# A change to a kernel

A Trainium2 kernel in raw Bass. Each change is traced through the code before it is run; then its result is given, and at the end why.

## The inputs

From the reference program:

~~~python
D_MODEL = 1024
BATCH = 1
SEQ = 256
DEPTH = 2
HEAD_DIM = 64
BRANCH_WIDTH = D_MODEL
N_BRANCH = 3
SSM_INNER = BRANCH_WIDTH
SSM_HEAD_DIM = 64
SSM_HEADS = SSM_INNER // SSM_HEAD_DIM
SSM_GROUPS = 4
SSM_HEADS_PER_GROUP = SSM_HEADS // SSM_GROUPS
SSM_STATE = 128
SSM_CONV_DIM = SSM_INNER + 2 * SSM_GROUPS * SSM_STATE
CONV_WIDTH = 4
SSD_CHUNK = 128
SWA_HEADS = BRANCH_WIDTH // HEAD_DIM
SWA_KV_HEADS = 4
SWA_GROUP = SWA_HEADS // SWA_KV_HEADS
SWA_WINDOW = 128
SWA_BLOCK = 128
FOX_HEADS = BRANCH_WIDTH // HEAD_DIM
FOX_BLOCK = 128
ROPE_THETA = 10000.0
NORM_EPS = 1e-6
IN_SIZES = (SSM_CONV_DIM, SSM_INNER, SSM_HEADS,
            SWA_HEADS * HEAD_DIM, SWA_KV_HEADS * HEAD_DIM, SWA_KV_HEADS * HEAD_DIM, BRANCH_WIDTH,
            FOX_HEADS * HEAD_DIM, FOX_HEADS * HEAD_DIM, FOX_HEADS * HEAD_DIM, FOX_HEADS, BRANCH_WIDTH,
            N_BRANCH * D_MODEL)
N_IN = sum(IN_SIZES)
DEPTH_2 = 1
MEM_LEN = 256
SSM_WIDTH = 512
SSM_GROUP = 16
SSM_STATE_2 = 64
def setup_inputs(seed=0):
    out = dict(first_inputs(seed))
    for name, value in second_inputs(seed + 1).items():
        if name != "x":
            out[name + "_2"] = value
    return out
def setup_inputs(seed=0):
    import zlib
    import numpy as np
    out = dict(_drawn_inputs(seed))
    spreads = {}
    factors = {'sinks': 3.731,
     'g_mem_2': 8.0,
     'lam_re_2': 64.0,
     'log_dt_2': 173.504,
     'c_im_2': 28.816,
     'g_q_2': 26.126,
     'g_k_2': 35.378,
     'g_qm_2': 6.594,
     'g_km_2': 7.961,
     'b_group_2': 52.976,
     'b_expert_2': 36.951,
     'lam_im_2': 8.0,
     'b_re_2': 8.0,
     'b_im_2': 8.0,
     'c_re_2': 8.0,
     'w_glu_2': 4.385,
     'g_ffn_2': 6.909}
    for name, (base, spread) in spreads.items():
        noise = np.random.default_rng([zlib.crc32(name.encode()), seed]).standard_normal(out[name].shape)
        drawn = base * np.exp(spread * noise) if base else spread * noise
        out[name] = __import__('jax').numpy.asarray(drawn.astype(out[name].dtype))
    for name, factor in factors.items():
        out[name] = (out[name] * factor).astype(out[name].dtype)
    return out
~~~

## The kernel

This version passes the check below. Parts that the changes do not touch are left out, as marked.

~~~python
from contextlib import ExitStack
from dataclasses import dataclass
import itertools
import numpy as np
import concourse.bass as bass
from concourse import mybir
F32 = mybir.dt.float32
F32R = mybir.dt.float32r
BF16 = mybir.dt.bfloat16
I32 = mybir.dt.int32
ALU = mybir.AluOpType
ACT = mybir.ActivationFunctionType
AX = mybir.AxisListType.X
ADD, SUB, MUL, MAX, MIN = ALU.add, ALU.subtract, ALU.mult, ALU.max, ALU.min
P = 128
D = 1024
S = 256
T = S // P
# ... lines 19 to 26 left out
PK = 2
CH = 512
# ... lines 29 to 43 left out
EXP, FF = 32, 512
NGRP, EPG = 4, 8
BLOCK_RANK = [0, 0, 1, 1, 2, 3, 4, 5, 6, 2] + list(range(7, EXP))
BLOCK_SKIP = [0, P, 0, P, 0, 0, 0, 0, 0, P] + [0] * (EXP - 7)
BLOCKS = len(BLOCK_RANK)
PAIRED = [min(S, 2 * S // (r + 1)) - skip <= P // 2 for r, skip in zip(BLOCK_RANK, BLOCK_SKIP)]
SLOTS = 2 * S
SLOT_QUARTERS = SLOTS // 256
LAST_START = [SLOTS - (P // 2 if paired else P) for paired in PAIRED]
UNITS_OF = 12
N_UNITS = UNITS_OF * BLOCKS
# ... lines 55 to 69 left out
    for _ in range(head):
# ... lines 71 to 77 left out
    for _ in main:
        pass
def run(steps):
    for _ in steps:
# ... lines 82 to 85 left out
        for _ in range(pieces):
            next(main)
    for _ in main:
        pass
def idle(n):
    for _ in range(n):
# ... lines 92 to 97 left out
    def __call__(self, sem, by=1):
        self.n[sem.name] = self.n.get(sem.name, 0) + by
        return self.n[sem.name]
class Own:
    def __init__(self, engine, sem):
        self.engine, self.sem, self.n = engine, sem, {}
        self.last = None
    def did(self, inst, sem=None, value=None):
        sem = self.sem if sem is None else sem
        if value is None:
            value = self.n.get(sem.name, 0) + 1
        self.n[sem.name] = value
        inst.then_inc(sem, 1)
        self.last = (sem, value)
    def prev(self):
        sem, value = self.last
        self.engine.wait_ge(sem, value)
class Banks:
    def __init__(self, slots):
        self.slots, self.at = slots, 0
    def turn(self):
        self.at += 1
        return self.slots[(self.at - 1) % len(self.slots)]
# ... lines 121 to 152 left out
def build(nc, d, out):
    ctx = ExitStack()
    with ctx:
        starts = {}
        def sb(name, cols, dt=F32):
            starts[name] = -(-nc.sbuf_base // 32) * 32
            return ctx.enter_context(nc.sbuf_tensor(name, [P, cols], dt))
        def over_tile(name, cols, tile, skip=0, dt=F32R):
            return nc.alloc_sbuf_tensor_at(name, [P, cols], dt, offset=starts[tile] + 4 * skip)
        def sem(name):
            return ctx.enter_context(nc.semaphore(name))
        own_act, own_dve, own_pool = sem("act"), sem("dve"), sem("pool")
        in_ident, in_consts, in_cols, in_rows, in_mem, in_pos = (sem("in_" + n) for n in ("ident", "consts", "cols", "rows", "mem", "pos"))
        in_x = [sem(f"in_x{i}") for i in range(2)]
        in_rows2, in_final, in_glu, in_router, stored = (sem(n) for n in ("in_rows2", "in_final", "in_glu", "in_router", "stored"))
# ... lines 168 to 173 left out
        full = [sem(f"full{i}") for i in range(8)]
        drained = [sem(f"drained{i}") for i in range(8)]
# ... lines 176 to 186 left out
        turns_made, turned_abs, table_made = sem("turns_made"), sem("turned_abs"), sem("table_made")
        quarter_scaled, quarter_used, x_final = sem("quarter_scaled"), sem("quarter_used"), sem("x_final")
        in_moe = [sem(f"in_moe{i}") for i in range(6)]
        m_hi, m_lo, m_used = sem("m_hi_made"), sem("m_lo_made"), sem("m_used")
# ... lines 191 to 196 stand in the diff
        small_cols = sb("small_cols", d["cols"].shape[1])
        x_t = sb("x", T * D)
        h_hi, h_lo = sb("h_hi", KD * S, F32R), sb("h_lo", KD * S, F32R)
        y_hi, y_lo = sb("y_hi", KD * S, F32R), sb("y_lo", KD * S, F32R)
        merged = sb("merged", T * D)
        R = [sb(f"r{i}", T * D) for i in range(11)]
# ... lines 203 to 208 left out
        scratch = [sb(f"scratch{i}", CH) for i in range(4)]
# ... lines 210 to 214 left out
        bank_all = ctx.enter_context(nc.psum_tensor("bank", [P, 8 * CH], F32))
        banks = [bank_all[:, i * CH:(i + 1) * CH] for i in range(8)]
        ident, upto, ones_gt = consts[:, 0:128], consts[:, 128:256], consts[:, 256:512]
# ... lines 218 to 225 left out
        x3, m3 = tok(x_t[:, :]), tok(merged[:, :])
# ... lines 227 to 266 left out
        top1, top2, hot1, hot2, tot, key_1, key_2 = stat(T), stat(T), stat(T * EPG), stat(T * EPG), stat(T), stat(T), stat(T)
# ... lines 268 to 433 left out
        ht = [tok(over_tile(f"ht_{n}", T * D, f"r{2 + i}")[:, :]) for i, n in enumerate(("hi", "lo"))]
        xs = tuple(by_k(over_tile(f"xs_{n}", KD * SLOTS, f"r{4 + 2 * j}")[:, :], KD) for j, n in enumerate(("hi", "lo")))
# ... lines 436 to 443 left out
        hid = [R[1][:, i * FF:(i + 1) * FF] for i in range(2)]
        def apart(ap, k):
            return ap.rearrange("p (c k) -> p k c", k=k)
        hid_t = [(over_tile(f"hid_hi{i}", FF, "r1", D + i * FF), over_tile(f"hid_lo{i}", FF, "r0", i * FF)) for i in range(2)]
# ... lines 448 to 453 stand in the diff
        y_out = [merged[:, i * D:(i + 1) * D] for i in range(2)]
        slots = over_tile("slots", T * SLOTS, "scratch0")[:, :].rearrange("p (t s) -> p t s", t=T)
        router = by_k(R[1][:, 0:KD * (NGRP + EXP)], KD)
        gain_row = R[1][:, D:2 * D]
# ... lines 458 to 466 left out
        position = bias_rows[1][:, 240:244]
        start_f, before, beyond = (bias_rows[1][:, 248 + 36 * i:248 + 36 * i + BLOCKS] for i in range(3))
        key_col, rank_col, count_col, offset_col = (bias_rows[1][0:EXP, 460 + i:461 + i] for i in range(4))
        expert_i = bias_rows[1][:, 464:464 + BLOCKS].bitcast(I32)
        offset_all, count_all = (bias_rows[0][:, c:c + BLOCKS] for c in (304, 172))
# ... lines 472 to 477 left out
        counting = consts[:, CH:2 * CH]
# ... lines 479 to 481 left out
        def halves(n):
            hi, lo = w_halves[n % 4]
            _, cols, k = pieces[n]
            return tuple(a[:, 0:k * cols].rearrange("p (k n) -> p k n", k=k) for a in (hi, lo))
        def raw_of(n):
            c = (n % 6) * PK * CH
            _, cols, k = pieces[n]
            return w_raw[:, c:c + k * cols].rearrange("p (k n) -> p k n", k=k)
        acc, used_at, last_pv = {}, {}, {}
# ... lines 491 to 500 left out
        def tensor_program(e):
# ... lines 502 to 505 left out
            def take(ring, key):
                b = ring.turn()
                uses[b] += 1
                if uses[b] > 1:
                    e.wait_ge(drained[b], uses[b] - 1)
                acc[key] = (b, uses[b])
                return b, banks[b]
            def await_drained(key):
                b, n = acc[key]
                e.wait_ge(drained[b], n)
            def transposes(key, blocks, width=4, first=0):
                for g, b0 in enumerate(range(0, len(blocks), width), first):
# ... lines 518 to 520 left out
                    done.then_inc(full[b], 1)
# ... lines 522 to 562 left out
            def dense(chunks):
                for c in chunks:
# ... lines 565 to 569 left out
                    if c.out == "turned":
# ... lines 571 to 574 left out
                        done.then_inc(full[b], 1)
# ... lines 576 to 578 left out
                    if c.whole:
                        mine = []
                        for i in range(T * c.n_k // PK):
# ... lines 582 to 592 left out
                            if k0 + PK == c.n_k:
                                done.then_inc(full[b], 1)
# ... lines 595 to 608 left out
                    for k0 in range(0, c.n_k, c.pk):
# ... lines 610 to 614 left out
                        ends = k0 + PK == c.n_k
                        for t, (b, bank) in enumerate(got):
# ... lines 617 to 620 left out
                            if ends:
                                done.then_inc(full[b], 1)
# ... lines 623 to 627 left out
            def attention(tag, units, heads, dv, keys_of, products, rest, v_of, p_buf, pT_buf):
                per_bank = min(CH // dv, heads)
                filled = {}
                for i in range(len(units) + 2):
                    if i < len(units):
# ... lines 633 to 635 left out
                        last = [products(h0 + j, t, got[j][1][:, 0:keys], not rest) for j in range(2)]
                        for added in rest:
                            last = [added(h0 + j, t, got[j][1][:, 0:keys]) for j in range(2)]
# ... lines 639 to 808 left out
            def sparse():
# ... lines 810 to 814 left out
                for t in range(T):
                    for par in range(2):
# ... lines 817 to 820 left out
                        done.then_inc(full[b], 1)
# ... lines 822 to 841 left out
            def ssm():
# ... lines 843 to 845 left out
                def inputs(u):
                    k, j2 = divmod(u, 2)
                    e.wait_ge(in_b[k % 2], 32 * (k // 2 + 1))
                    for w in range(2):
# ... lines 850 to 852 left out
                        done.then_inc(full[b], 1)
                def outputs(k):
# ... lines 855 to 861 left out
                    done.then_inc(full[b], 1)
# ... lines 863 to 875 left out
                for k in range(0, 4, 2):
# ... lines 877 to 880 left out
                    done.then_inc(full[b], 1)
# ... lines 882 to 886 left out
            def route_quarter(q):
# ... lines 888 to 894 left out
                if q == 3:
                    done.then_inc(full[b], 1)
# ... lines 897 to 907 left out
            def moe():
                gate_up, down, turned, chosen_banks, misc = Banks([0, 1]), Banks([2, 3]), Banks([4]), Banks([5, 6]), Banks([7])
# ... lines 910 to 921 left out
                e.matmul(bank[0:EXP, 3 * EXP:3 * EXP + 1], m1, ones_bf[:, 0:1], start=False, stop=True).then_inc(full[b], 1)
                e.wait_ge(order_in, 4)
                b, bank = take(turned, ("order",))
                e.matmul(bank[:, 0:EXP + 3 * BLOCKS], ones[0:EXP, :], order_cols, start=True, stop=True).then_inc(full[b], 1)
                def select(q, f, ring=chosen_banks):
# ... lines 927 to 932 left out
                    done.then_inc(full[b], 1)
                def turn_hidden(x):
                    await_drained(("up", x))
                    b, bank = take(turned, ("gate_t" if PAIRED[x] else "hid", x))
                    if PAIRED[x]:
                        await_drained(("gate", x))
                        for j, rows_of in enumerate((gate_rows[x % 2], up_rows[x % 2])):
                            if j:
                                done.then_inc(full[b], 1)
                                b, bank = take(chosen_banks, ("up_t", x))
                            for k in range(4):
                                done = e.transpose(bank[:, k * P:(k + 1) * P], rows_of[:, k * P:(k + 1) * P], ident)
                    else:
                        for k in range(4):
                            done = e.transpose(bank[:, k * P:(k + 1) * P], hid[x % 2][:, k * P:(k + 1) * P], ident)
                    done.then_inc(full[b], 1)
                e.wait_ge(slots_ready, 1)
                e.wait_ge(ht_hi_made, 2 * T)
                early = Banks([5, 6, 2, 3, 4, 0, 1])
                for n, f in enumerate(FIRST_FILLS):
                    if n == 2:
                        e.wait_ge(ht_lo_made, 2 * T)
                    select(0, f, early)
                for x in range(BLOCKS + 1):
                    for i in range(units_in(x)):
# ... lines 958 to 963 stand in the diff
                            for f in range(2 * i, 2 * i + 2):
                                await_drained(("xs", 0, f))
                        if 0 < x < BLOCKS and i == 0:
                            e.wait_ge(window_hi, x)
                            e.wait_ge(window_lo, x)
                        if i == units_in(x) - 4 and x:
                            await_drained(("up_t" if PAIRED[x - 1] else "hid", x - 1))
                            got = [take(down, ("down", x - 1, n)) for n in range(2)]
                        if whole_unit(u):
# ... lines 973 to 975 left out
                            for n, (b, bank) in enumerate(got):
                                done = e.matmul(bank[0:P // 2, :], hid_whole[(x - 1) % 2][:, k * P // 2:(k + 1) * P // 2],
                                                raw[:, n * CH:(n + 1) * CH], start=k == 0, stop=k == 3)
                        else:
                            e.wait_ge(m_lo, halved_before[u] + 1)
                            hi, lo = unit_halves(halved_before[u])
                            if x < BLOCKS and i < 8:
                                for j in range(2):
                                    k, cols = 2 * (i % 4) + j, slice(j * FF, (j + 1) * FF)
                                    if PAIRED[x]:
                                        both_halves = windows[x % 2][0][:, k, :]
                                        e.matmul(bank_up[:, :], both_halves, hi[:, cols], start=k == 0, stop=False)
                                        done = e.matmul(bank_up[:, :], both_halves, lo[:, cols], start=False, stop=k == KD - 1)
                                    else:
                                        done = product(bank_up[:, :], tuple(a[:, k, :] for a in stationary(x)), (hi[:, cols], lo[:, cols]), k == 0, k == KD - 1)
                            else:
                                k = i % 4
                                for n, (b, bank) in enumerate(got):
# ... lines 994 to 1000 left out
                                                   (hi[:, n * CH:(n + 1) * CH], lo[:, n * CH:(n + 1) * CH]), k == 0, k == 3)
                        done.then_inc(m_used, 1)
                        if i in fill_steps(x):
                            f = 2 * x + fill_steps(x).index(i)
# ... lines 1005 to 1010 stand in the diff
                e.wait_ge(masks_made, 1)
                weave(dense(L[l]["mamba"]), mamba(l), n_pieces(L[l]["mamba"]), MAMBA)
                weave(dense(L[l]["window"]), window(l), n_pieces(L[l]["window"]), WINDOW)
                weave(dense(L[l]["forget"]), forget(l), n_pieces(L[l]["forget"]), FORGET)
                if l < LAYERS - 1:
                    weave(dense(L[l]["last"]), next_norm(l + 1), n_pieces(L[l]["last"]), NEXT)
                else:
                    weave(dense(L[l]["last"]), prepare(), n_pieces(L[l]["last"]), PREPARE)
# ... lines 1019 to 1025 left out
            weave(dense(e2["last"]), bridge(), n_pieces(e2["last"]), BRIDGE)
            moe()
        @block.vector
        def vector_program(v):
# ... lines 1030 to 1032 left out
            def await_full(key):
                b, n = acc[key]
                v.wait_ge(full[b], n)
                return b, n, banks[b]
            def await_drained(key):
                b, n = acc[key]
                v.wait_ge(drained[b], n)
            def tt(out_, a, b, op, sem=None, value=None):
                o.did(v.tensor_tensor(out_, a, b, op), sem, value)
            def ts(out_, a, s1, s2, op0, op1=None, sem=None, value=None):
                o.did(v.tensor_scalar(out_, a, s1, s2, op0) if op1 is None else v.tensor_scalar(out_, a, s1, s2, op0, op1), sem, value)
            def stt(out_, a, s1, b, op0, op1, sem=None, value=None):
                o.did(v.scalar_tensor_tensor(out_, a, s1, b, op0, op1), sem, value)
# ... lines 1046 to 1069 left out
            def split_half(s, half):
                for j in range(T):
# ... lines 1072 to 1075 left out
                    tt(by_k(scratch[2 + j][:, :], 4), by_k(bank[:, :], 4), bc(small_cols[:, s.col0 + 4 * half:s.col0 + 4 * half + 4], P), MUL, drained[b], n)
# ... lines 1077 to 1092 left out
            def do_split(s):
# ... lines 1094 to 1100 left out
                if s.col0 is None:
                    for g, (hi, lo), k in groups:
                        b, n, bank = await_full(("split", s.tag, g))
                        v.wait_ge(half_made, nx(half_made))
                        tt(lo, by_k(bank[:, 0:w * P], w), hi.bitcast(F32), SUB, drained[b], n)
                    return
                for g in range(len(groups) + 1):
                    if g < len(groups):
# ... lines 1109 to 1112 left out
                        tt(by_k(scratch[2 + g % 2][:, 0:w * P], w), by_k(bank[:, 0:w * P], w), bc(small_cols[:, s.col0 + k:s.col0 + k + w], P), MUL, drained[b], n)
# ... lines 1114 to 1117 left out
            def evict(c, tiles):
                for t in tiles if c.out != "turned" else ():
                    if c.out == "silu":
# ... lines 1121 to 1124 left out
                        stt(c.dst(t), e_t[:, 0:c.n], 1.0, bank[:, 0:c.n], ADD, MUL, drained[b], n)
                    elif c.out == "branch" and c.whole:
# ... lines 1127 to 1129 left out
                        if c.first:
                            stt(c.dst(t), g, 1.0, bank[:, :], ADD, MUL, drained[b], n)
                        else:
                            stt(g, g, 1.0, bank[:, :], ADD, MUL, drained[b], n)
                            o.prev()
                            tt(c.dst(t), c.dst(t), g, ADD, merged_ready)
                    elif c.out == "branch":
                        await_drained(((c.name[0], "gate", c.name[2]), t))
                        b, n, bank = await_full((c.name, t))
                        if c.first:
                            stt(c.dst(t), scratch[2 + t][:, :], 1.0, bank[:, :], ADD, MUL, drained[b], n)
                        else:
                            stt(scratch[2 + t][:, :], scratch[2 + t][:, :], 1.0, bank[:, :], ADD, MUL, drained[b], n)
                            o.prev()
                            tt(c.dst(t), c.dst(t), scratch[2 + t][:, :], ADD, merged_ready)
                    elif c.out == "residual":
# ... lines 1146 to 1148 left out
                        else:
                            stt(c.dst(t), bank[:, :], 0.5, c.dst(t), MUL, ADD, drained[b], n)
# ... lines 1151 to 1459 left out
            def table(half):
# ... lines 1461 to 1470 left out
                for i in range(2):
                    cols = slice(i * D, (i + 1) * D)
# ... lines 1473 to 1574 left out
            def ssm():
# ... lines 1576 to 1613 left out
                def skip(k):
                    b, n, bank = await_full(("ys", k))
                    dcol = small_cols[:, COLS2["d_skip"] + k:COLS2["d_skip"] + k + 1]
                    stt(ysT[:, k, :], uT[:, k, :], dcol, bank[:, 0:S], MUL, ADD, drained[b], n)
# ... lines 1618 to 1659 left out
            def gain_quarter(q):
                half, t = QUARTERS[q]
                await_drained((("out2", half), t))
                cols = slice(half * CH, (half + 1) * CH)
# ... lines 1664 to 1677 left out
            def route():
# ... lines 1679 to 1686 left out
                for t in range(T):
                    stt(lg3[:, t, :], lv[:, t, 0:NGRP], r[:, t:t + 1], b_grp, MUL, ADD)
                    stt(le3[:, t, :], lv[:, t, NGRP:NGRP + EXP], r[:, t:t + 1], b_exp, MUL, ADD, *((drained[b], n) if t == T - 1 else ()))
# ... lines 1690 to 1730 left out
                ts(order_cols[:, 0:EXP], ident[0:EXP, 0:EXP], offset_col, None, MUL, sem=order_in)
# ... lines 1732 to 1737 left out
                tt(tok(place), tok(bank[:, 0:T * EXP]), offset.unsqueeze(1).to_broadcast([P, T, EXP]), ADD, drained[b], n)
                tt(count_all, by_rank[:, EXP + BLOCKS:EXP + 2 * BLOCKS], block_skip, SUB)
                tt(offset_all, by_rank[:, EXP + 2 * BLOCKS:EXP + 3 * BLOCKS], block_skip, ADD, drained[bo], no)
# ... lines 1741 to 1747 left out
            def slots_of(q):
                cols = slice(q * 256, (q + 1) * 256)
                for t in range(T):
                    ts(slots[:, t, cols], counting[:, cols], position[:, t:t + 1], None, ALU.is_equal)
                o.prev()
                for t in range(T):
                    stt(slots[:, t, cols], counting[:, cols], position[:, T + t:T + t + 1], slots[:, t, cols].bitcast(F32), ALU.is_equal, ADD,
                        slots_ready if t == T - 1 else None)
            def starts():
                tt(start_f, offset_all, block_last, MIN)
                o.prev()
                o.did(v.tensor_copy(start_i, start_f), starts_ready)
                tt(before, offset_all, start_f, SUB)
# ... lines 1761 to 1763 left out
                ts(before, before, lane, SKIP, ALU.is_gt, MUL)
                ts(beyond, beyond, lane, SKIP, ALU.is_le, MUL)
                o.prev()
                stt(before, start_f, lane, before, ADD, ADD)
# ... lines 1768 to 1773 stand in the diff
                v.wait_ge(ht_hi_made, q + 1)
                stt(dst[1], src, row_r[:, t:t + 1], dst[0].bitcast(F32), MUL, SUB, ht_lo_made)
            def weights():
                tt(tok(lg), tok(lg), bc(g_gate, NGRP), SUB, soft_in)
                tt(top2, top2, top1, SUB, soft_in)
# ... lines 1779 to 1781 left out
                ts(tot, top2, 1.0, None, ADD)
# ... lines 1783 to 1785 left out
                o.did(v.reciprocal(top1, tot))
                o.prev()
                tt(top2, top2, top1, MUL)
# ... lines 1789 to 1794 left out
            def move_window(x):
# ... lines 1796 to 1800 left out
                if x >= 2:
                    v.wait_ge(m_used, first_unit(x - 2) + 8)
                v.tensor_copy(window_parts(x)[1], xs[1][:, :, bass.DynSlice(start, SLOTS - LAST_START[x])]).then_inc(window_lo, 1)
            def moe():
# ... lines 1805 to 1822 left out
                for x in range(BLOCKS + 1):
                    for i in range(units_in(x)):
                        u = first_unit(x) + i
                        y = x if i == 8 else 0 if (x, i) == (1, 0) else None
                        if y is not None and y < BLOCKS:
# ... lines 1828 to 1830 left out
                            v.wait_ge(m_used, first_unit(y) + 8)
                            if PAIRED[y]:
                                o.did(v.tensor_copy(by_k(up_rows[y % 2], 4), apart(banks[bu][:, :], 4)), drained[bu], nu)
                            else:
                                tt(by_k(hid[y % 2], 4), apart(banks[bu][:, :], 4), by_k(hid[y % 2], 4), MUL, drained[bu], nu)
                        if x and i == (3 if x < BLOCKS else 0):
# ... lines 1837 to 1851 left out
                            else:
                                tt(lo[:, :], bank[:, :], hi[:, :].bitcast(F32), SUB, drained[b], n)
                        for n in halves_due(u):
                            low_half(n)
                        if halves_of and (i == 5 or x == BLOCKS):
                            at, whole, part = halves_of.pop()
                            v.wait_ge(hid_product, sum(PAIRED[:at]))
                            tt(part[1], whole[:, P:2 * P], part[0].bitcast(F32), SUB, hid_halves)
                        if late and late[0][0] <= u:
                            fill(*late.pop(0)[1])
                        if i in fill_steps(x):
                            f = 2 * x + fill_steps(x).index(i)
                            if f % 2:
                                late.append((u + 1, (1, f)))
                        if i == (8 if x else 4) and x + 1 < BLOCKS:
# ... lines 1867 to 1882 stand in the diff
                    split_half(L[l]["h"], 0)
                yield
                split_half(L[l]["h"], 1)
                row_factor()
                yield
                if l == 0:
# ... lines 1889 to 1893 left out
                    o.did(v.tensor_copy(idbf[:, :], ident), masks_made)
                    v.wait_ge(gates_hi, 1)
                    tt(gates_half[1], gates_raw, gates_half[0].bitcast(F32), SUB, gates_lo)
# ... lines 1897 to 1926 left out
        def scalar_program(a):
# ... lines 1928 to 1931 left out
            def await_full(key):
                b, n = acc[key]
                a.wait_ge(full[b], n)
                return b, banks[b]
            def await_drained(key):
                b, n = acc[key]
                a.wait_ge(drained[b], n)
            def feed(upto):
                while n_fed[0] <= min(upto, n_halved - 1):
# ... lines 1941 to 1945 left out
                    a.copy(halves(n)[0], raw_of(n)).then_inc(w_hi, 1)
# ... lines 1947 to 1961 left out
            def split_half(s, half):
                for j in range(T):
                    await_drained(("split", s.tag, 2 * half + j))
                    a.copy(s.pair[0][:, 4 * half:4 * half + 4, j * P:(j + 1) * P], by_k(scratch[2 + j][:, :], 4)).then_inc(half_made, 1)
            def do_split(s):
                w = width_of(s)
                if s.whole:
                    for g, (dst,), k in groups_of(s) if s.col0 is None else ():
                        b, bank = await_full(("split", s.tag, g))
                        if s.scale is None:
                            a.copy(dst, by_k(bank[:, 0:w * P], w)).then_inc(drained[b], 1)
# ... lines 1973 to 1975 left out
                for g, (hi, lo), k in groups_of(s):
                    if s.col0 is None:
                        b, bank = await_full(("split", s.tag, g))
                        a.copy(hi, by_k(bank[:, 0:w * P], w)).then_inc(half_made, 1)
                    else:
                        await_drained(("split", s.tag, g))
                        a.copy(hi, by_k(scratch[2 + g % 2][:, 0:w * P], w)).then_inc(half_made, 1)
            def evict(c, tiles):
                if c.out == "turned":
# ... lines 1985 to 1987 left out
                    a.copy(c.dst, bank[0:c.n, 0:S]).then_inc(drained[b], 1)
                    return
                for t in tiles:
                    if c.out == "plain":
                        b, bank = await_full((c.name, t))
                        if c.whole:
                            a.copy(c.dst(t), bank[:, 0:c.n]).then_inc(drained[b], 1)
# ... lines 1995 to 1997 left out
                    elif c.out == "silu":
# ... lines 1999 to 2001 left out
                        a.activation(scratch[len(silus) % 2][:, 0:c.n], bank[:, 0:c.n], ACT.Tanh, scale=row_h[:, t:t + 1]).then_inc(tanh_made, 1)
# ... lines 2003 to 2006 left out
                    elif c.out == "gate":
# ... lines 2008 to 2012 left out
                        a.activation(scratch[2 + t][:, :], bank[:, :], ACT.Tanh, scale=row_h[:, t:t + 1]).then_inc(drained[b], 1)
# ... lines 2014 to 2036 left out
            def copy_out(key, dst):
                b, bank = await_full(key)
                a.copy(dst, bank).then_inc(drained[b], 1)
            def copy_blocks(key, yT_, n_k):
                w = min(4, n_k)
                for g in range(T * n_k // w):
                    t, k = divmod(g * w, n_k)
                    b, bank = await_full(key + (g,))
                    a.copy(yT_[:, k:k + w, t * P:(t + 1) * P], by_k(bank[:, 0:w * P], w)).then_inc(drained[b], 1)
# ... lines 2046 to 2120 left out
            def window(l):
                b, bank = await_full(("inv", l, 0))
                a.copy(inverse, bank[0:3, 0:S]).then_inc(drained[b], 1)
# ... lines 2124 to 2196 left out
            def fill(q, f):
                b, bank = await_full(("xs", q, f))
                a.copy(xs[0][:, f:f + 2, q * 256:(q + 1) * 256], by_k(bank[:, :], 2)).then_inc(drained[b], 1)
            def move_window(x):
# ... lines 2201 to 2205 left out
                if x >= 2:
                    a.wait_ge(m_used, first_unit(x - 2) + 8)
                a.copy(window_parts(x)[0], xs[0][:, :, bass.DynSlice(start, SLOTS - LAST_START[x])]).then_inc(window_hi, 1)
            def high_half(n):
                u = halved_units[n]
                a.wait_ge(in_moe[load_of(u)[0]], 16 * (load_of(u)[1] + 1))
                if n >= RING:
                    a.wait_ge(m_used, halved_units[n - RING] + 1)
                elif n == 0:
                    await_full(("router",))
                a.copy(unit_halves(n)[0], unit_raw(u)).then_inc(m_hi, 1)
            def copy_quarter(q):
                half, t = QUARTERS[q]
                b, bank = await_full(("split", "ffn", q))
                a.copy(h_all[:, 4 * half:4 * half + 4, t * P:(t + 1) * P], by_k(bank[:, :], 4)).then_inc(drained[b], 1)
# ... lines 2221 to 2239 left out
            def moe():
# ... lines 2241 to 2251 left out
                for x in range(BLOCKS + 1):
                    for i in range(units_in(x)):
                        u = first_unit(x) + i
                        if i == 0 and x >= 2:
                            a.wait_ge(m_used, u)
                            if x >= 4:
                                a.wait_ge(scattered[x % 2], 16 * (x // 2 - 1))
                            for n in range(2):
                                b, _ = acc[("down", x - 2, n)]
                                rows_of = P // 2 if PAIRED[x - 2] else P
                                a.copy(y_out[x % 2][0:rows_of, n * CH:(n + 1) * CH], banks[b][0:rows_of, :]).then_inc(drained[b], 1)
                        if x and i == (3 if x < BLOCKS else 0):
# ... lines 2264 to 2266 left out
                            else:
                                b, bank = await_full(("hid", x - 1))
                                a.copy(hid_t[(x - 1) % 2][0][:, :], bank[:, :]).then_inc(hid_hi_made, 1)
                        for n in halves_due(u):
                            high_half(n)
                        if x and PAIRED[x - 1] and i == (4 if x < BLOCKS else 0):
                            a.wait_ge(hid_done, sum(PAIRED[:x]))
                            a.copy(hid_part[(x - 1) % 2][0], hid_whole[(x - 1) % 2][:, P:2 * P]).then_inc(hid_product, 1)
# ... lines 2275 to 2282 left out
                        if x < BLOCKS and i == 5:
                            b, n = acc[("gate", x)]
                            a.wait_ge(m_used, first_unit(x) + 4)
                            if PAIRED[x]:
                                a.copy(by_k(gate_rows[x % 2], 4), apart(banks[b][:, :], 4)).then_inc(drained[b], 1)
                            else:
                                a.activation(by_k(hid[x % 2], 4), apart(banks[b][:, :], 4), ACT.Silu).then_inc(drained[b], 1)
# ... lines 2290 to 2299 stand in the diff
                    a.wait_ge(in_x[0], 16 * T)
                yield
                split_half(L[l]["h"], 1)
                if l == 0:
                    squares(x3, normed, 0)
# ... lines 2305 to 2308 left out
                squares(x3, normed, 1).then_inc(squares_summed, 1)
                a.wait_ge(factor_made, l + 1)
                yield
                if l == 0:
                    a.wait_ge(in_gates, 16 * LAYERS)
                    a.copy(gates_half[0], gates_raw).then_inc(gates_hi, 1)
# ... lines 2315 to 2344 left out
        def pool_program(g):
# ... lines 2346 to 2367 left out
            def scale_quarter(k):
# ... lines 2369 to 2378 left out
                g.tensor_tensor(c0, c0, tmc[1], SUB)
# ... lines 2380 to 2383 left out
            def braided():
                g.wait_ge(bias_used, sum(c.bias is not None for e in L for c in e["forget"] + e["last"]))
                for k in range(4):
                    scale_quarter(k)
            def store_rows(x):
                if x == 0:
                    g.wait_ge(rows_ready, 1)
                for key in (("down", x, 0), ("down", x, 1)):
                    b, n = acc[key]
                    g.wait_ge(drained[b], n)
                n = P // 2 if PAIRED[x] else P
                g.indirect_dma_start(d["y_rows"][:, :], bass.IndirectOffsetOnAxis(ap=row_i[0:n, x:x + 1], axis=0), y_out[x % 2][0:n, :], None,
# ... lines 2396 to 2409 stand in the diff
            o.prev()
            norm_root()
            store_gates()
            for l in range(LAYERS):
                per = len([c for c in L[l]["forget"] + L[l]["last"] if c.bias is not None])
# ... lines 2415 to 2419 left out
            for _ in range(3):
# ... lines 2421 to 2424 left out
        def sync_program(s):
# ... lines 2426 to 2441 left out
            def load_rows(l):
# ... lines 2443 to 2446 left out
                s.dma_start(rows[:, 0:80], d["rows"][:, r0:r0 + 80].to_broadcast([P, 80])).then_inc(in_rows, 16)
            def prepare():
# ... lines 2449 to 2454 left out
                s.dma_start(pos_i[:, T:T + S], d["pos"].to_broadcast([P, S])).then_inc(in_pos, 16)
# ... lines 2456 to 2464 left out
            def ssm():
                yield
                for u in range(8):
                    if u in (1, 3):
                        for w in range(2):
                            b, n = acc[("bu", u // 2, 1, w)]
                            s.wait_ge(full[b], n)
                        load_b(u // 2 + 2)
                    if u in (3, 5):
                        b, n = acc[("ys", (u - 3) // 2)]
                        s.wait_ge(full[b], n)
# ... lines 2476 to 2482 left out
            def load_x(half):
                for t in range(T):
                    s.dma_start(x3[:, t, half * CH:(half + 1) * CH], d["x"][t * P:(t + 1) * P, half * CH:(half + 1) * CH]).then_inc(in_x[half], 16)
            load_x(0)
            s.dma_start(ident, d["consts"][:, 0:P]).then_inc(in_ident, 16)
            feed(0)
            s.dma_start(small_cols[:, :], d["cols"]).then_inc(in_cols, 16)
# ... lines 2490 to 2504 left out
            s.dma_start(rows2[:, :], d["rows"][:, r0:r0 + n_small].to_broadcast([P, n_small])).then_inc(in_rows2, 16)
            b, n = acc[("memT", 3)]
            s.wait_ge(full[b], n)
            s.dma_start(R[9][:, 0:D], d["rows"][:, ROWS2["final"]:ROWS2["final"] + D].to_broadcast([P, D])).then_inc(in_final, 16)
# ... lines 2509 to 2515 left out
            def load_half(expert, x, kind, j):
                slot = 2 * ("w_gate", "w_up", "w_down").index(kind) + j
                if x:
                    u = first_unit(x - 1) + 2 * slot if slot < 4 else first_unit(x) + 8 + 2 * j
                    s.wait_ge(*((m_used, u + 2) if whole_unit(u) else (m_lo, halved_before[u + 2])))
# ... lines 2521 to 2525 left out
            def bridge():
# ... lines 2527 to 2531 left out
                s.dma_start(gain_row, d["rows"][:, ROWS2["ffn"]:ROWS2["ffn"] + D].to_broadcast([P, D])).then_inc(in_gain, 16)
                s.wait_ge(y_ssm_done, 1)
                s.dma_start(counting, d["consts"][:, 1280:1280 + CH]).then_inc(in_counting, 16)
                s.dma_start(bias_rows[0][:, 0:3 * BLOCKS], d["consts"][:, 1280 + CH:1280 + CH + 3 * BLOCKS]).then_inc(in_blocks, 16)
                b, n = acc[("split", ("mem", 2), 1)]
                s.wait_ge(full[b], n)
                yield from idle(len(BRIDGE))
            weave(dense(e2["last"]), bridge(), n_pieces(e2["last"]), BRIDGE)
# ... lines 2540 to 2544 left out
            for x in range(BLOCKS + 2):
                if x < BLOCKS:
                    experts.append(s.value_load(expert_i[0:1, x:x + 1], min_val=0, max_val=EXP - 1))
                    load_half(experts[x], x, "w_gate", 0)
                    load_half(experts[x], x, "w_gate", 1)
                for j in range(2):
                    load_down(x - 2, j, True)
                    if x < BLOCKS:
# ... lines 2553 to 2562 stand in the diff
    c[:, 0:128] = np.eye(P)
    c[:, 128:256] = i[:, None] <= i[None, :]
    c[:, 256:384] = 1.0
    c[:, 384:512] = i[:, None] > i[None, :]
    c[:, 512:640] = np.where(i[:, None] >= i[None, :], 0.0, NEG)
# ... lines 2568 to 2586 left out
def kernel(**inputs):
# ... lines 2588 to 2592 left out
    cols, at = [], []
# ... lines 2594 to 2646 left out
    d["y_rows"] = nc.dram_tensor("y_rows", (2 * S, D), F32, kind="Internal").ap()
# ... lines 2648 to 2651 left out
~~~

## The check

Each version is built for the chip and then run in the instruction-level simulator with its race detector on. The run must end, and the outputs must be finite and agree with the reference within bounds. A version can fail by a data race, a semaphore race, a deadlock, NaN or inf, wrong values, a read of memory that it has not written, or a refusal by the build. The simulator fills memory that was never written with NaN and refuses most reads of bytes that still belong to an earlier tile.

## Change 1, to the kernel above

~~~diff
--- before.py
+++ after.py
@@ -191,6 +191,7 @@
         in_gain, ht_hi_made, ht_lo_made, mask_ready, slots_ready = (sem(n) for n in ("in_gain", "ht_hi_made", "ht_lo_made", "mask_ready", "slots_ready"))
         router_ready, gained_made, token_factor, in_counting = (sem(n) for n in ("router_ready", "gained_made", "token_factor", "in_counting"))
         order_in, order_ready, in_blocks, hid_hi_made, hid_product, hid_halves, hid_done = (sem(n) for n in ("order_in", "order_ready", "in_blocks", "hid_hi_made", "hid_product", "hid_halves", "hid_done"))
+        last_in, rows_cleared, ends_summed = (sem(n) for n in ("last_in", "rows_cleared", "ends_summed"))
         starts_ready, rows_ready, own_rows_ready, window_hi, window_lo = (sem(n) for n in ("starts_ready", "rows_ready", "own_rows_ready", "window_hi_made", "window_lo_made"))
         scattered, in_y = ([sem(f"{n}{i}") for i in range(2)] for n in ("scattered", "in_y"))
         consts = sb("consts", 1280)
@@ -448,6 +449,12 @@
         gate_rows, up_rows = hid, [over_tile(f"up_rows{i}", FF, "r1", D + i * FF, F32)[:, :] for i in range(2)]
         gate_t, hid_whole = ([over_tile(f"{n}{i}", FF // 2, "r0", i * FF + j * FF // 2, F32)[:, :] for i in range(2)] for j, n in enumerate(("gate_t", "hid_whole")))
         gate_silu_t = [h[:, 0:FF // 2] for h in hid]
+        last_blocks = (BLOCKS - 2, BLOCKS - 1)
+        last_by_token = scratch[1][:, 0:2 * P].rearrange("p (w t s) -> p w t s", w=2, t=T)
+        of_last = scratch[1][:, 2 * P:3 * P].rearrange("p (t s) -> p t s", t=T)
+        last_mask = scratch[1][:, 3 * P:4 * P].rearrange("p (w s) -> p w s", w=2)
+        last_weights = scratch[0][0:P // 2, :].rearrange("p (w t s) -> p w t s", w=2, t=T)
+        own_rows = [[R[3][:, 0:D], R[3][:, D:2 * D]], [R[2][:, D:2 * D], R[0][:, D:2 * D]]]
         def two_sums(bank):
             return bank.rearrange("p (k h s) -> p k s h", k=4, h=2)
         hid_part = [tuple(over_tile(f"hid_part_{n}{i}", P, "r1", D + i * FF + j * P)[:, :] for j, n in enumerate(("hi", "lo"))) for i in range(2)]
@@ -958,6 +965,22 @@
                         u = first_unit(x) + i
                         if x and i == (2 if x < BLOCKS else 0):
                             turn_hidden(x - 1)
+                        if (x, i) == (3, 0):
+                            e.wait_ge(last_in, 1)
+                            b, bank = take(misc, ("last",))
+                            for w in range(2):
+                                for t in range(T):
+                                    c = (2 * w + t) * P
+                                    done_last = e.transpose(bank[0:P // 2, c:c + P], last_by_token[:, w, t, :], ident)
+                            done_last.then_inc(full[b], 1)
+                        if x == BLOCKS and i == 0:
+                            await_drained(("last",))
+                            ends = Banks([0, 1, 7, 5])
+                            for n in range(2):
+                                await_drained(("down", last_blocks[0], n))
+                                for t in range(T):
+                                    _, bank_end = take(ends, ("end", t, n))
+                                    e.matmul(bank_end[:, :], last_weights[:, 0, t, :], y_out[last_blocks[0] % 2][0:P // 2, n * CH:(n + 1) * CH], start=True, stop=False)
                         if x < BLOCKS and i in (0, 4):
                             b_up, bank_up = take(gate_up, (("gate", "up")[i // 4], x))
                         if x == 0 and i < 4:
@@ -1005,6 +1028,12 @@
                             if f == 0:
                                 e.wait_ge(slots_ready, 2)
                             select(1, f)
+                for n in range(2):
+                    await_drained(("down", last_blocks[1], n))
+                    for t in range(T):
+                        b = acc[("end", t, n)][0]
+                        e.matmul(banks[b][:, :], last_weights[:, 1, t, :], y_out[last_blocks[1] % 2][0:P // 2, n * CH:(n + 1) * CH],
+                                 start=False, stop=True).then_inc(ends_summed, 1)
             for l in range(LAYERS):
                 weave(dense(L[l]["first"]), first(l), n_pieces(L[l]["first"]), FIRST, 0)
                 e.wait_ge(in_consts, 16)
@@ -1768,6 +1797,19 @@
                 o.prev()
                 tt(row_i, before, beyond, ADD, rows_ready)
                 ts(position_i, position, -1.0, None, ADD, sem=own_rows_ready)
+            def last_rows():
+                places = counting[:, LAST_START[-1]:SLOTS]
+                for w, x in enumerate(last_blocks):
+                    ts(last_mask[:, w, :], places, offset_all[:, x:x + 1], None, ALU.is_gt)
+                o.prev()
+                tt(last_mask[:, 0, :], last_mask[:, 0, :], last_mask[:, 1, :], SUB)
+                for t in range(T):
+                    ts(of_last[:, t, :], places, position[:, t:t + 1], top1[:, t:t + 1], ALU.is_equal, MUL)
+                    ts(last_by_token[:, 1, t, :], places, position[:, T + t:T + t + 1], top2[:, t:t + 1], ALU.is_equal, MUL)
+                o.prev()
+                tt(of_last, of_last, last_by_token[:, 1, :, :], ADD)
+                o.prev()
+                tt(last_by_token, of_last.unsqueeze(1).to_broadcast([P, 2, T, P // 2]), last_mask.unsqueeze(2).to_broadcast([P, 2, T, P // 2]), MUL, last_in)
             def low_quarter(q):
                 half, t = QUARTERS[q]
                 dst, src = quarter_of(q)
@@ -1867,16 +1909,24 @@
                             move_window(x + 1)
                         if (x, i) == (1, 5):
                             next(weighing)
-                b, n = acc[("down", BLOCKS - 1, 1)]
-                v.wait_ge(m_used, N_UNITS)
-                v.wait_ge(scattered[(BLOCKS - 1) % 2], 16 * ((BLOCKS - 1) // 2))
-                o.did(v.tensor_copy(y_out[(BLOCKS - 1) % 2][0:P // 2, CH:D], banks[b][0:P // 2, :]), drained[b], n)
+                        if (x, i) == (2, 5):
+                            o.prev()
+                            last_rows()
+                        if (x, i) == (3, 5):
+                            b, n, bank = await_full(("last",))
+                            o.did(v.tensor_copy(last_weights.rearrange("p w t s -> p (w t s)"), bank[0:P // 2, :]), drained[b], n)
                 for t in range(T):
                     v.wait_ge(in_y[t], 32)
-                    yt = R[2 + t][:, :].rearrange("p (c d) -> p c d", c=2)
-                    stt(x3[:, t, :], yt[:, 0, :], top1[:, t:t + 1], x3[:, t, :], MUL, ADD)
-                    o.prev()
-                    stt(x3[:, t, :], yt[:, 1, :], top2[:, t:t + 1], x3[:, t, :], MUL, ADD, x_final)
+                    stt(x3[:, t, :], own_rows[t][0], top1[:, t:t + 1], x3[:, t, :], MUL, ADD)
+                    o.prev()
+                    stt(x3[:, t, :], own_rows[t][1], top2[:, t:t + 1], x3[:, t, :], MUL, ADD)
+                o.prev()
+                for n in range(2):
+                    for t in range(T):
+                        v.wait_ge(ends_summed, n * T + t + 1)
+                        bank = banks[acc[("end", t, n)][0]]
+                        cols = slice(n * CH, (n + 1) * CH)
+                        tt(x3[:, t, cols], x3[:, t, cols], bank[:, :], ADD, x_final)
             def first(l):
                 if l == 0:
                     v.wait_ge(in_cols, 16)
@@ -2290,10 +2340,11 @@
                         if (x, i) == (1, 3):
                             softmax(lg)
                             softmax(top2)
-                b, n = acc[("down", BLOCKS - 1, 0)]
                 a.wait_ge(m_used, N_UNITS)
                 a.wait_ge(scattered[(BLOCKS - 1) % 2], 16 * ((BLOCKS - 1) // 2))
-                a.copy(y_out[(BLOCKS - 1) % 2][0:P // 2, 0:CH], banks[b][0:P // 2, :]).then_inc(drained[b], 1)
+                for n in range(2):
+                    b, _ = acc[("down", BLOCKS - 1, n)]
+                    a.copy(y_out[(BLOCKS - 1) % 2][0:P // 2, n * CH:(n + 1) * CH], banks[b][0:P // 2, :]).then_inc(drained[b], 1)
             def first(l):
                 if l == 0:
                     split_half(L[l]["h"], 0)
@@ -2396,14 +2447,20 @@
                                      bounds_check=2 * S - 1, oob_is_err=False).then_inc(scattered[x % 2], 16)
             def moe():
                 norm_root()
-                for x in range(BLOCKS):
+                for x in range(last_blocks[0]):
                     store_rows(x)
+                    if x == 0:
+                        g.wait_ge(scattered[0], 16)
+                        o.did(g.memset(own_rows[0][0][0:P // 2, :], 0.0))
+                        o.prev()
+                        g.dma_start(d["y_rows"][LAST_START[-1]:SLOTS, :], own_rows[0][0][0:P // 2, :]).then_inc(rows_cleared, 16)
+                        g.wait_ge(rows_cleared, 16)
                 g.wait_ge(own_rows_ready, 1)
                 for i in range(2):
-                    g.wait_ge(scattered[i], 16 * ((BLOCKS + 1 - i) // 2))
+                    g.wait_ge(scattered[i], 16 * ((last_blocks[0] + 1 - i) // 2))
                 for t in range(T):
                     for c in range(2):
-                        g.indirect_dma_start(R[2 + t][:, c * D:(c + 1) * D], None, d["y_rows"][:, :],
+                        g.indirect_dma_start(own_rows[t][c], None, d["y_rows"][:, :],
                                              bass.IndirectOffsetOnAxis(ap=position_i[:, c * T + t:c * T + t + 1], axis=0),
                                              bounds_check=SLOTS - 1, oob_is_err=False).then_inc(in_y[t], 16)
             o.did(g.memset(minus_half, -0.5))
@@ -2553,10 +2610,11 @@
                         load_half(experts[x], x, "w_up", j)
                 for j in range(2):
                     load_down(x - 1, j, False)
-            for t in range(T):
-                s.wait_ge(x_final, t + 1)
-                s.dma_start(out[t * P:(t + 1) * P, :], x3[:, t, :]).then_inc(stored, 16)
-            s.wait_ge(stored, 16 * T)
+            for n in range(2):
+                for t in range(T):
+                    s.wait_ge(x_final, n * T + t + 1)
+                    s.dma_start(out[t * P:(t + 1) * P, n * CH:(n + 1) * CH], x3[:, t, n * CH:(n + 1) * CH]).then_inc(stored, 16)
+            s.wait_ge(stored, 32 * T)
 def shape_constants():
     i = np.arange(P)
     c = np.zeros((P, 1280 + CH + 3 * BLOCKS), np.float32)
~~~

### Trace

1. Hunks in order.
   - Semaphores `last_in`, `rows_cleared`, `ends_summed` added.
   - Views: `last_by_token`, `of_last`, `last_mask` in scratch1; `last_weights` in scratch0 partitions 0-63; `own_rows` in r3 (both halves), r2 second half, r0 second half.
   - Tensor: four transposes into the `misc` bank 7 at (3,0); four opening matmuls into `ends` = banks 0, 1, 7, 5 at x == BLOCKS, i == 0; four closing matmuls after the loop.
   - Vector: `last_rows()` at (2,5), a copy to `last_weights` at (3,5), a new tail; the old copy of the last down bank goes.
   - Scalar: both halves of the last `y_out` copied.
   - Pool: only blocks below `last_blocks[0]` are scattered; 64 rows of `y_rows` are zeroed.
   - Sync: output stored in four pieces.

2. Constants. `BLOCK_RANK` has 10 + 25 = 35 entries, so BLOCKS = 35 and `last_blocks` = (33, 34). `BLOCK_SKIP` has 10 + 25 = 35 too. Ranks 30 and 31 give min(256, 512//31 = 16) and 16, both at most 64, so both are paired: 64 rows, LAST_START = 448, SLOTS = 512. Slots are ordered by rank, so blocks 33 and 34 hold the experts with the fewest tokens, at the end.

3. Do slots of the last two experts always lie in 448..511? Together they hold at most 16 + 16 = 32 of 512 rows, so their offsets are at least 480. Mask w = (place > offset_all[x]); difference mask0 − mask1 covers block 33, mask1 covers block 34. Is `is_gt` off by one? The row code uses `ts(before, before, lane, SKIP, ALU.is_gt, MUL)` and `ts(position_i, position, -1.0, None, ADD...)`, so positions are 1-based while offsets are 0-based. The values of `counting` are left out, but `slots` compares `counting` with `position`, so `counting` is on that same 1-based scale. A place greater than the offset is then in the block. This closes. `block_skip` is zero for both blocks.

4. Row alignment: are the y_out rows of blocks 33 and 34 indexed by slot − 448? start = min(offset, LAST_START) = 448, since the offset is at least 480. The window then covers slots 448..511, and row s of y_out is slot 448+s. `last_weights[s, w, t, :]` as lhsT [64, 128] times y_out[0:64] gives tokens by columns. Rows of the window outside the block hold finite values, weighted by 0.

5. Gather of own rows: position_i still points at slots 448..511 for those tokens, and their rows must be finite. Blocks 0..32 scatter only their own rows; rows of blocks 33 and 34 are never scattered, so the memset zeros supply them. `g.dma_start(d["y_rows"][LAST_START[-1]:SLOTS, :]...)` is issued after block 0's scatter and awaited. Could it erase block 0's rows, or those of another block already stored? Block 0 holds at most 128 rows of rank 0. Rows 448..511 belong to late ranks unless few experts have tokens; rank 0 capped at 256 tokens is split as blocks 0 and 1. The wait `g.wait_ge(scattered[0], 16)` completes block 0's scatter first, and block 0's rows are slots 0..127. Non-own rows are diverted by SKIP out of bounds. Blocks 1 onward come after on the same Pool queue, after `rows_cleared`. Ordered in DRAM.

6. Memset target: `own_rows[0][0]` = r3 columns 0:1024. What lives in r3? `ht` "hi" is over r2 and "lo" over r3, each T*D. They are the moving or stationary side of `select`, which reads ht lo until the last fill. Select runs at q = 0 in the early part and q = 1 in-loop, with `f = 2 * x + fill_steps(x).index(i)`. The memset on Pool writes r3 columns 0:1024 after block 0's scatter. `store_rows(0)` waits `drained` of ("down",0,0) and ("down",0,1). Those drains come from Scalar at x = 2, i = 0, after `m_used` reaches u = first_unit(2). KD is D/P = 8; f steps by two in `xs[0][:, f:f + 2, ...]` or pairs. Are all fills issued by x = 1?

7. FIRST_FILLS and `fill_steps` are left out. Tensor at x == 0, i < 4 awaits ("xs",0,f) for f in 2i..2i+1, so f runs 0..7 for q = 0; `SLOT_QUARTERS` = 2, so `select(1, f)` also has f 0..7. With f = 2x + index and two steps per block, f 0..7 spans x = 0..3. The printed prefix `if f == 0: e.wait_ge(slots_ready, 2); select(1, f)` fits that. So the Tensor reads ht at x = 0, 1, 2, 3.

8. Is the memset ordered after `select(1, 6)` and `select(1, 7)` at x = 3? Block 0's scatter depends on Scalar's copy at (2,0), which needs `m_used` = first_unit(2), and on `rows_ready`. From there the scatter takes some microseconds, while Tensor goes on through block 2 and block 3, with no wait on `scattered[0]` or on the memset. If `fill_steps(x)` yields steps for x = 2 and 3, then select reads ht lo in r3 concurrently. The Pool waits printed are `rows_ready`, `drained` of the down banks, `scattered[0]` ≥ 16, and none on the fill's `full` or `drained`. Before the change the r3 gather came only after the last scatters, so it was safe.

9. What could close that? `xs` quarter 1 covers slots 256..511, needed by the window of later blocks. Block 1 starts at slot up to 128 and spans at most 128 columns, so it ends by 256; block 2 is rank 1 (up to 256 rows), starting at up to 256. `move_window(x + 1)` copies all k of xs at a run-time `start`, so block 2's window can need slots past 256. It is issued at `i == (8 if x else 4)` with x = 1, and its offset is any of the counts, so quarter 1 must be filled before (1,8). All eight f values (or four pairs) must therefore be filled by then for any routing. `late.append((u + 1, (1, f)))` for odd f, and Scalar's `a.copy(xs[0][:, f:f + 2, ...])` takes two k per f, so f cannot be two per bank beyond f+1: with KD = 8, f in `fill(q, f)` selects k = f, f+1 when f is even. A window of block 1 needs starts up to 128 plus 128, so quarter 0 suffices there, but block 2's window at (1,8) needs quarter 1. If f ran 2x + index over x = 0..3, block 2's window could need columns not yet filled at (1,8); so `fill_steps` must place all fills in x = 0 and 1, which corrects step 8. `2 * x` then means up to several steps in x = 0, with the rest in x = 1. Tensor's selects precede its `m_used` of first_unit(2), which the Scalar copy awaits; matmuls complete in program order per the Trainium skill on TensorE. The memset is thereby after every read of ht lo, and `low_quarter` writes precede those. The exact list is unseen.

10. `own_rows[1][1]` is r0's second half and r2's second half; gathers follow the scatters of block 32. hid_lo, gate_t and hid_whole lie in r0 from 0 to 2*FF = 1024, below D; the offsets i*FF+j*256 stay under 1024. r0 columns 1024:2048 have no printed user in moe. r2 second half is ht hi, finished by step 9. xs takes r4 to r7. Gather waits: blocks 0..32 give even 17 = (33+1)//2 and odd 16 = 33//2, correct.

11. scratch use. `slots` spans scratch0 from T*SLOTS = 1024 columns, so scratch0 and scratch1. `last_rows` writes scratch1 at (2,5). Selects by step 9 are done in Tensor by first_unit(2), and Vector at (2,0..5) has passed waits on `m_used` of first_unit(1)+8 for y = 1 and, at later steps, halves and hid of block 1. At (2,3) Vector awaits ("hid" or gate_t, 1), which Tensor issues at (2,2); that follows every select. Closed. `last_weights` at (3,5), scratch0, later still. `top1`/`top2` come from `weights` at (1,5), with `o.prev()` before `last_rows`. `counting` in consts 512:1024 and `position` in bias_rows persist on the printed lines.

12. misc bank 7: count pass used it earlier; take() waits `drained`. ends uses [0, 1, 7, 5]: take awaits drained of gate/up 34, ("last",) and bank 5. Sequence by n then t: (t0,n0)=0, (t1,n0)=1, (t0,n1)=7, (t1,n1)=5. Bank 5 alternates with 6 among `up_t` transposes; turn_hidden(34) at x == BLOCKS, i == 0 comes just before and may take bank 5 or 6. If 5, `take` awaits its drain, which Scalar or Vector does at (35,0) without waiting on the closing work: Scalar's (35,0) first copies block 33, then continues. That copy awaits `m_used` u = first_unit(35), already issued. No cycle. Down banks 2 and 3 are retaken after i = units_in−4 = 0: ("down",34) after the opening matmuls; block 33's banks drain through `await_drained`. y_out[33%2=1] is written by Scalar with `scattered[1]` ≥ 16*(35//2−1)=16*16 = 256; odd blocks 1..31 give 16, met. Block 34: `scattered[0]` ≥ 16*17, blocks 0..32 give 17, met.

13. `start=True` clears its own bank only, each bank holds one group. Operand dtypes are F32 both. Output stores: `x_final` counts 1..4 in n*T+t order, matches; `stored` 64 = 32*T, sound. x3's first two `stt` have `o.prev()` between; the adds follow an `o.prev()` for t = 1 only, in-order Vector completions covering t = 0.

14. Riskiest new access: the Pool memset of r3 against `select`; it rests on the `m_used` wait at (2,0) together with the need for full quarter 1 before block 2's window. No fault follows from the printed lines; the forecast is a pass, with the unseen `fill_steps` as the main doubt.

Verdict before the run: it passes the check (chance of passing: 66 in 100).

### Result

The version passed the check.

## Why change 1 passed

A near version deadlocked:

~~~text
DeadlockException: Deadlock detected!
simulate(): machine quiescent with 9 timeline(s) still parked — deadlock:
  Core 0: DVE is stuck at I-14615 (TensorTensor, kernel.py:1070): full0 (Sem136) is 55 and must be >= 90. Everything found on this core that adds to it has run; PE I-9749 (Matmult, kernel.py:1035) is the last in program order.
  Core 0: ACT is stuck at I-20800 (EventSemaphore, just after kernel.py:2346): barrier_Pool_Activation_PE_DVE_SP_release (Sem97) is 0 and must be >= 1. PL I-20809 (EventSemaphore) would add 4, but comes 1 instruction after I-20808, where PL is stuck.
[cut]
~~~

From that version to this one:

~~~diff
--- before.py
+++ after.py
@@ -192,5 +192,5 @@
         router_ready, gained_made, token_factor, in_counting = (sem(n) for n in ("router_ready", "gained_made", "token_factor", "in_counting"))
         order_in, order_ready, in_blocks, hid_hi_made, hid_product, hid_halves, hid_done = (sem(n) for n in ("order_in", "order_ready", "in_blocks", "hid_hi_made", "hid_product", "hid_halves", "hid_done"))
-        last_in, rows_cleared = sem("last_in"), sem("rows_cleared")
+        last_in, rows_cleared, ends_summed = (sem(n) for n in ("last_in", "rows_cleared", "ends_summed"))
         starts_ready, rows_ready, own_rows_ready, window_hi, window_lo = (sem(n) for n in ("starts_ready", "rows_ready", "own_rows_ready", "window_hi_made", "window_lo_made"))
         scattered, in_y = ([sem(f"{n}{i}") for i in range(2)] for n in ("scattered", "in_y"))
@@ -1034,5 +1034,5 @@
                         b = acc[("end", t, n)][0]
                         e.matmul(banks[b][:, :], last_weights[:, 1, t, :], y_out[last_blocks[1] % 2][0:P // 2, n * CH:(n + 1) * CH],
-                                 start=False, stop=True).then_inc(full[b], 1)
+                                 start=False, stop=True).then_inc(ends_summed, 1)
             for l in range(LAYERS):
                 weave(dense(L[l]["first"]), first(l), n_pieces(L[l]["first"]), FIRST, 0)
@@ -1924,5 +1924,6 @@
                 for n in range(2):
                     for t in range(T):
-                        b, _, bank = await_full(("end", t, n))
+                        v.wait_ge(ends_summed, n * T + t + 1)
+                        bank = banks[acc[("end", t, n)][0]]
                         cols = slice(n * CH, (n + 1) * CH)
                         tt(x3[:, t, cols], x3[:, t, cols], bank[:, :], ADD, x_final)
~~~

The risk lay in how the Vector tail learns that an `("end", t, n)` bank is finished. `take` raises `uses[b]` at every call and stores that count in `acc`, and `await_full` demands it of `full[b]`. In the expert loop the gate and up products signal only `done.then_inc(m_used, 1)`, and their readers wait on `m_used`. So each gate take advances the use count of bank 0 and leaves `full[0]` behind.

The near version incremented `full[b]` on the closing matmuls and called `await_full(("end", t, n))`. The message says full0 "is 55 and must be >= 90". The gap is 35, which is BLOCKS, one gate take per block, with `gate_up` = `Banks([0, 1])`. No instruction was left to supply it; the parked barrier instructions likely follow from that.

This version uses `.then_inc(ends_summed, 1)` and `v.wait_ge(ends_summed, n * T + t + 1)`. Four matmuls, issued n outer and t inner, give 1 to 4. By the Trainium skill's TensorE page matmuls complete in program order, so each value names its sum. The deciding rule comes from the code; the message supplies the count.

On a chip. No chip run of this version is shown, and a pass in the simulator leaves that open.

The trace in hindsight. The forecast was right, but no step asked why the tail waits on `ends_summed` rather than `full[b]`. Step 12 checks the takes against `drained` only, and step 13 checks `x_final` and `stored`.

Step 7's "the Tensor reads ht at x = 0, 1, 2, 3" was a guess on `fill_steps`, withdrawn in step 9. Step 9 then guesses too: "up to several steps in x = 0". Since `2 * x` starts x = 1 at f = 2, x = 0 has two fills if each f is selected once. Its "for any routing" premise also goes beyond the passing run, which shows one routing. The pass shows that the detector reported no race between the r3 memset and `select`; the fill schedule stays unseen. Step 10 misnames a view: `own_rows[1][1]` is r0's second half alone, and r2's second half is `own_rows[1][0]`.

To carry over. When a new consumer waits on a per-bank counter through a shared use count, check that every earlier take of that bank also incremented that counter. Here takes signalled through `m_used` did not.
